# A change to a kernel

A Trainium2 kernel in raw Bass. Each change is traced through the code before it is run; then its result is given, and at the end why.

## The inputs

From the reference program:

~~~python
D_MODEL = 1024
BATCH = 1
SEQ = 256
DEPTH = 1
D_MIX = D_MODEL
RWKV_WIDTH = D_MIX // 2
RWKV_HEAD_DIM = 64
RWKV_HEADS = RWKV_WIDTH // RWKV_HEAD_DIM
DECAY_LORA = 64
ICLR_LORA = 64
GATE_LORA = 128
GLA_V_WIDTH = D_MIX - RWKV_WIDTH
GLA_HEADS = 4
GLA_DV = GLA_V_WIDTH // GLA_HEADS
GLA_DK = GLA_DV // 2
GLA_K_WIDTH = GLA_HEADS * GLA_DK
GLA_GATE_LORA = 16
GLA_TAU = 16.0
GLA_CHUNK = 16
N_GROUPS = 4
EXPERTS_PER_GROUP = 8
N_EXPERTS = N_GROUPS * EXPERTS_PER_GROUP
TOP_K = 2
D_EXPERT = 512
MOE_BLOCK = 128
RMS_EPS = 1e-6
RWKV_GN_EPS = 64e-5
RWKV_SPLITS = (RWKV_WIDTH, RWKV_WIDTH, RWKV_WIDTH, DECAY_LORA, DECAY_LORA, ICLR_LORA, ICLR_LORA, GATE_LORA)
GLA_SPLITS = (GLA_K_WIDTH, GLA_K_WIDTH, GLA_V_WIDTH, GLA_GATE_LORA, GLA_GATE_LORA, GLA_V_WIDTH)
RWKV_COLS = sum(RWKV_SPLITS)
D_IN_PROJ = RWKV_COLS + sum(GLA_SPLITS)
DEPTH_2 = 2
N_EVEN = (DEPTH_2 + 1) // 2
N_ODD = DEPTH_2 // 2
Q_BLOCK = 128
EPS = 1e-6
SB_HEADS = 8
SB_HEAD_DIM = 64
MLA_HEADS = 8
def setup_inputs(seed=0):
    out = dict(first_inputs(seed))
    for name, value in second_inputs(seed + 1).items():
        if name != "x":
            out[name + "_2"] = value
    return out
def setup_inputs(seed=0):
    import zlib
    import numpy as np
    out = dict(_drawn_inputs(seed))
    spreads = {}
    factors = {'rw_ln_b': 4.122,
     'moe_b_coarse': 3.5,
     'moe_b_fine': 3.016,
     'att_q_latent_norm_2': 5.425,
     'att_kv_latent_norm_2': 3.754,
     'att_q_norm_2': 3.385,
     'att_k_norm_2': 4.162,
     'ssm_norm_2': 42.958,
     'ssm_a_re_2': 200.0,
     'dffn_norm_2': 5.68,
     'moe_norm_2': 4.348,
     'ssm_a_im_2': 2.9,
     'ssm_log_dt_2': 2.913,
     'ssm_b_re_2': 2.863,
     'ssm_b_im_2': 3.255,
     'ssm_c_re_2': 2.995,
     'ssm_c_im_2': 2.827}
    for name, (base, spread) in spreads.items():
        noise = np.random.default_rng([zlib.crc32(name.encode()), seed]).standard_normal(out[name].shape)
        drawn = base * np.exp(spread * noise) if base else spread * noise
        out[name] = jnp.asarray(drawn.astype(out[name].dtype))
    for name, factor in factors.items():
        out[name] = (out[name] * factor).astype(out[name].dtype)
    return out
~~~

## The kernel

This version passes the check below. Parts that the changes do not touch are left out, as marked.

~~~python
from contextlib import ExitStack
import numpy as np
import concourse.bass as bass
from concourse import mybir
F32 = mybir.dt.float32
ALU = mybir.AluOpType
ACT = mybir.ActivationFunctionType
AXX = mybir.AxisListType.X
P = 128
T = 256
TT = T // P
D = 1024
KT = D // P
CH = 64
NCH = T // CH
HD = 64
NH = 8
HP = NH // 2
NLEV = 6
DIRS = 2
W = NH * HD
EXPM = float(np.exp(np.float32(-0.5)))
# ... lines 23 to 32 left out
MR, MN, MQK = 32, 64, 96
N_E1, F1 = 32, 512
N_E2, F2 = 8, 3584
FC = 512
NFC = F2 // FC
CAP = P
HALF = CAP // 2
QUART = CAP // 4
THIRDS = 3 * QUART
ROOM = (CAP, THIRDS, THIRDS) + (HALF,) * 5
WIDE = sum(w > HALF for w in ROOM)
# ... lines 44 to 78 left out
    k["reset"] = np.concatenate([np.tile(t % CH != 0, (P, 1)), np.tile(t % CH != CH - 1, (P, 1))], 1)
# ... lines 80 to 85 left out
    half = MR // 2
# ... lines 87 to 100 left out
        self.banks, self.filled, self.emptied = banks, filled, emptied
        self.at, n = {}, 0
# ... lines 103 to 108 left out
    def claim(self, pe, n):
        if n >= len(self.banks):
            pe.wait_ge(self.emptied, n - len(self.banks) + 1)
        return self.bank(n)
# ... lines 113 to 115 left out
    def landed(self, eng, n):
        eng.wait_ge(self.emptied, n + 1)
class Own:
    def __init__(self, eng, sem):
        self.eng, self.sem, self.n = eng, sem, 0
    def __call__(self, ins):
        ins.then_inc(self.sem, 1)
        self.n += 1
        return self.n
    def settle(self):
        if self.n:
            self.eng.wait_ge(self.sem, self.n)
def block_kernel(nc, a, out):
    ctx = ExitStack()
    with ctx:
        def sb(name, shape, dt=F32, stack=None):
            return (stack or ctx).enter_context(nc.sbuf_tensor(name, shape, dt))
        def sem(name):
            return ctx.enter_context(nc.semaphore(name))
# ... lines 135 to 139 left out
        hT = sb("hT", [P, KT, T])
        st = sb("st", [P, 96])
        slot = [sb(f"slot{i}", [P, KT, FC]) for i in range(3)]
        def pcol(name, i=0, n=1):
            o = PAR[name][0] + i
            return par[:, o:o + n]
# ... lines 146 to 148 left out
        def cst(name, i=0, n=None):
            o, m = C0[name]
            n = m if n is None else n
            return con[:, o + i * n:o + i * n + n]
        ident = cst("ident")
        psum = [ctx.enter_context(nc.psum_tensor(f"ps{i}", [P, 512], F32)) for i in range(8)]
# ... lines 155 to 176 left out
        rw = ExitStack()
# ... lines 178 to 180 left out
        AR = sb("AR", [P, 4, TT, 2, P], stack=rw)
        BK = sb("BK", [P, 2, 4, T], stack=rw)
        BKh = sb("BKh", [P, 2, 4, T], stack=rw)
        Rf = sb("Rf", [P, TT, 4, P], stack=rw)
        GT = sb("GT", [P, NCH, 4, HD], stack=rw)
        Hc = sb("Hc", [P, NCH, 4, HD], stack=rw)
        S = sb("S", [P, NCH, 4, HD], stack=rw)
        kds = sb("kds", [P, 4, T], stack=rw)
        Vt = sb("Vt", [P, TT, W], stack=rw)
        sca = sb("sca", [P, 3, 4 * T], stack=rw)
        kk = sb("kk", [P, 4, T], stack=rw)
        w2 = sb("w2", [P, W], stack=rw)
        a2 = sb("a2", [P, W], stack=rw)
        pT = sb("pT", [P, 15, T], stack=rw)
        raw = sb("raw", [P, 2, 2, T + 2], stack=rw)
        g2 = raw[:, 0].rearrange("p a b -> p (a b)")[:, 0:W]
        both = xn[:, 0, 0:2 * T].rearrange("p (a b) -> p a b", a=2)
# ... lines 198 to 209 stand in the diff
        sqkT = sb("sqkT", [P, 8, T], stack=att)
        sV = sb("sV", [P, TT, W], stack=att)
# ... lines 212 to 296 left out
        v_filled, v_emptied = sem("v_filled"), sem("v_emptied")
        s_filled, s_emptied = sem("s_filled"), sem("s_emptied")
        dve_own, act_own = sem("dve_own"), sem("act_own")
        meansq = sem("meansq")
# ... lines 301 to 309 left out
        shifted = sem("shifted")
        gate_in = sem("gate_in")
        lora_act = sem("lora_act")
        kk_sq = sem("kk_sq")
# ... lines 314 to 319 stand in the diff
        heads_ready = sem("heads_ready")
        stick_filled, stick_emptied = sem("stick_filled"), sem("stick_emptied")
# ... lines 322 to 351 left out
        inv_at = {}
# ... lines 353 to 358 left out
        V = Ring(psum[0:4], v_filled, v_emptied, [
# ... lines 360 to 362 left out
            + [(f"rw{d}_{n}", c) for d in range(DIRS) for n, c in (("l", 8), ("inv", len(inv_at)), ("g", 2), ("r", 2), ("o", 2), ("s", 2), ("y", 2))]
            + [("bonus", 1), ("gate", 2), ("mixT", 4), ("wout", 4), ("ln2", 4), ("route1", 1), ("rank1", 1),
               ("att", 4), ("lat", 2), ("q_up", 4), ("kv_up", 4), ("wout2", 4),
               ("dffn", 4), ("ffn", 4 * NFC), ("ssm", 4), ("u", 2), ("glu", 4),
# ... lines 367 to 374 stand in the diff
        sticks = Ring(psum[0:2], stick_filled, stick_emptied, [(f"{n}{p}", 2) for p in range(HP) for n in ("z", "sums")])
# ... lines 376 to 379 left out
        class Experts:
# ... lines 381 to 402 left out
            def walk(self, eng, expert):
                expert(0, 0, 2, True, False)
                base = 2 + self.first_len
# ... lines 406 to 433 left out
        class Mixed:
            def __init__(self):
# ... lines 436 to 442 left out
                half = [(k, c) for k in range(WIDE, N_E2) for c in range(NFC)]
# ... lines 444 to 468 left out
            def ends(self, n):
# ... lines 470 to 506 left out
        def rw_item(i):
            return S_.at["rw_k"] + i if i < 3 else S_.at["rw_rest"] + i - 3
# ... lines 509 to 536 left out
        ROOTS = ["ln1", "gla", "kk", "gn", "ln2", "halves", "lat", "heads", "dffn", "ssm", "moe"]
# ... lines 538 to 540 left out
        def _(sp):
            def load(name, src, ring=None, item=None):
                if isinstance(ring, Ring):
                    sp.wait_ge(ring.filled, item + 1)
                elif ring is not None:
                    sp.wait_ge(ring, item)
                i, n = loads[name]
                sp.dma_start(slot[i][:, 0:src.shape[1], 0:src.shape[2]], src).then_inc(slot_in[i], 16)
            sp.dma_start(x_sb[:], a["x"][0].rearrange("(t p) d -> p t d", p=P)).then_inc(x_in, 16)
            sp.dma_start(par[:], a["par"]).then_inc(first_in, 16)
            sp.dma_start(ident, a["con"][:, 0:P]).then_inc(first_in, 16)
# ... lines 552 to 558 left out
            load("g3", win(2), S_, S_.at["gl_qk"] + 1)
            load("r1", win(4), S_, S_.at["gl_v"] + 1)
            load("r0", win(3), S_, S_.at["gl_og"] + 1)
            sp.wait_ge(mixed, 1)
# ... lines 563 to 572 stand in the diff
                s = 3 * parity
                if vwait is not None:
# ... lines 575 to 623 left out
            sp.wait_ge(v_emptied, V.at["glu"] + 4)
# ... lines 625 to 655 left out
        def _(pe):
            def mm(o, l, r, start=True, stop=True):
                return nc.tensor.matmul(o, l, r, start=start, stop=stop)
# ... lines 659 to 699 left out
            for d in range(DIRS):
# ... lines 701 to 708 left out
                for t in range(TT):
                    for k in range(2):
                        q, tk = (2 * t + k) * P, slice(t * P, t * P + P)
# ... lines 712 to 764 left out
            def lora(d):
                lo = 64 * d
                for i, (wt, src) in enumerate(((w2, 12), (a2, 13))):
                    for j in range(2):
                        b = S_.claim(pe, S_.at[f"rw{d}_lora"] + 2 * i + j)
                        for k in range(2):
                            c = (2 * j + k) * P
                            last = mm(b[:, k * T:k * T + T], wt[lo:lo + 64, c:c + P], pT[lo:lo + 64, src, :])
                        last.then_inc(S_.filled, 1)
# ... lines 774 to 780 left out
            for j in range(2):
                b = V.claim(pe, V.at["kk"] + j)
                for k in range(2):
                    last = mm(b[:, k * T:k * T + T], cst("headones"), BK[:, 0, 2 * j + k, :])
# ... lines 785 to 830 stand in the diff
                    for h in range(NH):
                        for r in half:
# ... lines 833 to 835 left out
                for l in range(2, NLEV + 1):
# ... lines 837 to 842 left out
                    if l < NLEV:
                        for t in range(TT):
                            V.landed(pe, base + inv_at["w", l, t])
                            by_head(base + inv_at["x", l, t], t, XT, WM)
                    for t in range(TT):
# ... lines 848 to 861 stand in the diff
                        V.landed(pe, base + inv_at["mq", l])
# ... lines 863 to 901 left out
                for t in range(TT):
                    b = V.claim(pe, V.at[f"rw{d}_o"] + t)
                    for h in range(NH):
                        hc = slice(h * 64, h * 64 + 64)
                        for r in half:
# ... lines 907 to 912 stand in the diff
                    c0 = order[i + 1]
                    src = Hc[:, order[0]] if i == 0 else S[:, c0]
# ... lines 915 to 917 left out
                    for h in range(NH):
                        o = 64 * (h % 2)
# ... lines 920 to 925 stand in the diff
                    o = 64 * e
                    for g in order[1:]:
                        t, c = g // 2, g % 2
                        src = Hc[:, order[0]] if g == order[1] else S[:, g]
                        for k in range(4):
# ... lines 931 to 936 stand in the diff
                for k in range(4):
                    last = mm(b[:, t * NH + 2 * k:t * NH + 2 * k + 2], kds[:, k, t * P:t * P + P],
                              cst("headones")[:, 0:128:64])
# ... lines 940 to 942 left out
            for t in range(TT):
                b = V.claim(pe, V.at["gate"] + t)
                mm(b[:, :], pT[:, 14, t * P:t * P + P], g2[:, :]).then_inc(V.filled, 1)
# ... lines 946 to 1367 left out
            def values(t):
                project(S_.claim(pe, S_.at[f"sv{t}"])[:, :], arrived(pe, "a2"), t, 0, 512).then_inc(S_.filled, 1)
# ... lines 1370 to 1522 left out
        def _(act):
            own = Own(act, act_own)
            def f(o, i, func, bias=0.0, scale=1.0, **k):
                return nc.scalar.activation(o, i, func, bias=bias, scale=scale, **k)
            def root(name, o, i):
                act.wait_ge(meansq, ROOTS.index(name) + 1)
                f(o, i, ACT.Sqrt).then_inc(rooted, 1)
# ... lines 1530 to 1548 left out
            for d in range(DIRS):
                end = 0 if d else CH - 1
# ... lines 1551 to 1556 left out
                f(gPc[:, d, :], cend, ACT.Exp, scale=1 / 16).then_inc(gl_val, 1)
# ... lines 1558 to 1566 left out
            def rw_raw(i):
                m = 2 if RW_ORDER[i] < 7 else 1
                if i < 2:
                    act.wait_ge(raw_clear, 1)
                else:
                    act.wait_ge(shifted, i - 1)
                b = S_.take(act, rw_item(i))
                f(raw[:, i % 2, 0:m, 1:T + 1], b[:, 0:m * T].rearrange("p (a b) -> p a b", a=m), ACT.Copy
                  ).then_inc(S_.emptied, 1)
            def rates(d):
                for i, name in enumerate(("w0", "a0")):
                    for j in range(2):
# ... lines 1579 to 1587 stand in the diff
            f(pT[:, 12, :], pT[:, 12, :], ACT.Tanh).then_inc(lora_act, 1)
# ... lines 1589 to 1614 stand in the diff
                    empty(n + 1, (BKt[:, t, 0, :], whole, 1.0))
                    empty(n + 2, (BKt[:, t, 1, :], whole, 1.0))
# ... lines 1617 to 1624 stand in the diff
                    for g in range(2):
                        empty(S_.at[f"rw{d}_tam"] + 2 * t + g,
# ... lines 1627 to 1640 left out
            def gathered(x):
                def one(i, k, base, first, last):
                    at = {n: j for j, n in enumerate(x.items(first, last))}
                    ph = x.phase(k, first)
                    for c in range(x.nfc):
                        act.wait_ge(x.x_filled, base + at[f"gate{c}"] + 1)
                        if not (first and c == 0):
                            up = at[f"up{c - 1}"] if c else x.back[f"up{x.nfc - 1}"]
                            act.wait_ge(x.x_emptied, base + up + 1)
# ... lines 1650 to 1653 left out
            for t in range(TT):
                f(lg[:, t, 0:4], lg[:, t, 0:4], ACT.Exp, bias=st[:, 10 + t:11 + t], accum_out=st[:, 12 + t:13 + t])
                f(wexp[:, t, :], lm[:, t, :], ACT.Exp, bias=st[:, 14 + t:15 + t])
                f(st[:, 18 + t:19 + t], top[:, t, 1:2], ACT.Exp, bias=st[:, 14 + t:15 + t]).then_inc(logit_exp, 1)
            def quads(x):
                m, ring = quads1, quads1.ring
                for e in range(N_E1):
                    b = ring.take(act, ring.at["hid", e])
                    act.sem_inc(gate_read, 1)
                    act.sem_inc(gu_read, 1)
# ... lines 1664 to 1669 left out
                    act.sem_inc(down_read, 1)
# ... lines 1671 to 1714 left out
            for hp in range(HP):
                act.wait_ge(w_arg, hp + 1)
                f(wT, la, ACT.Exp).then_inc(w_exp, 1)
# ... lines 1718 to 1727 left out
            f(p16(0), pcol("ldt", 0, 16), ACT.Exp).then_inc(s5_val, 1)
# ... lines 1729 to 1738 left out
            for t in range(TT):
                for c in range(2):
# ... lines 1741 to 1744 left out
                    f(gsig, b[:, :], ACT.Sigmoid).then_inc(S_.emptied, 1)
            root("moe", st[:, 4:6], st[:, 2:4])
            act.wait_ge(logit_max, 2)
            for t in range(TT):
                f(wexp[:, t, 0:8], lm[:, t, 0:8], ACT.Exp, bias=st[:, 14 + t:15 + t])
                f(st[:, 18 + t:19 + t], top[:, t, 1:2], ACT.Exp, bias=st[:, 14 + t:15 + t]).then_inc(logit_exp, 1)
            def packed(x):
                m, ring = mix2, mix2.ring
                for n, (k, c) in enumerate(m.seq):
                    rows_ = slice(0, ROOM[k])
                    if m.wide(k):
                        act.wait_ge(m.gate_filled, m.gates_before(n) + 1)
                        src = psum[7]
                    else:
                        src = ring.take(act, ring.at["hid", n])
                    act.sem_inc(gate_read, 1)
                    if n:
                        ring.landed(act, ring.at["hid", n - 1])
                    f(sgx[rows_, :], src[rows_, :], ACT.Silu).then_inc(m.silu, 1)
                    if ROOM[k] == THIRDS:
                        b = ring.take(act, ring.at["hid", n])
                        f(part[:, 0, :], b[HALF:CAP, :], ACT.Copy).then_inc(m.up_copied, 1)
# ... lines 1767 to 1772 stand in the diff
                    pool.wait_ge(s5y.filled, i)
                for m in range(2):
                    nc.gpsimd.tensor_tensor(hsin[:, m], scanned[:, m],
                                            rot[:, 1, 2 * i + m, :].unsqueeze(1).to_broadcast([P, 2, T]),
                                            ALU.mult).then_inc(s5_hsin, 1)
        @block.vector
        def _(dve):
            own = Own(dve, dve_own)
            vec = nc.vector
            def tt(o, x, y, op):
                return vec.tensor_tensor(o, x, y, op)
            def ts(o, x, s1, op0, s2=None, op1=None):
                return vec.tensor_scalar(o, x, s1, s2, op0, op1) if op1 is not None else \
                    vec.tensor_scalar(o, x, s1, None, op0)
            def stt_(o, x, s, y, op0, op1):
                return vec.scalar_tensor_tensor(out=o, in0=x, scalar=s, in1=y, op0=op0, op1=op1)
            def do(ins):
                own(ins)
                own.settle()
            def signal(ins, s, value):
                ins.then_inc(s, 1)
                dve.wait_ge(s, value)
            def flat(x):
                return x.rearrange("p a b -> p (a b)")
            def spread(col, n):
                return col.unsqueeze(2).to_broadcast([col.shape[0], col.shape[1], n])
            def tiled(x, n):
                return x.unsqueeze(1).to_broadcast([x.shape[0], n, x.shape[1]])
            def rooted_(name):
                dve.wait_ge(rooted, ROOTS.index(name) + 1)
            def mean_square(name, i, o, n, eps):
                signal(ts(o, i, 1.0 / n, ALU.mult, eps, ALU.add), meansq, ROOTS.index(name) + 1)
            def norm(name, dst=None):
# ... lines 1806 to 1813 left out
                for t in range(TT):
                    ins = ts((dst or xn)[:, t, :], x_sb[:, t, :], st[:, 6 + t:7 + t], ALU.mult)
                    if t == 0 or dst is not None:
                        own(ins)
                if dst is None:
                    ins.then_inc(normed, 1)
# ... lines 1820 to 1855 left out
            for d in range(DIRS):
                way = slice(None, None, -1) if d else slice(None)
                end = 0 if d else CH - 1
                for k in range(2):
                    own(vec.tensor_tensor_scan(gc[:, d, k, way], cst("reset", d, T)[:, way],
                                               gz[:, d, k * T:k * T + T][:, way], 0.0, ALU.mult, ALU.add))
                own.settle()
                by_chunk = gc[:, d].rearrange("p k (c s) -> p (k c) s", s=CH)
                tt(gce[:, d].rearrange("p k (c s) -> p (k c) s", s=CH), spread(by_chunk[:, :, end], CH), by_chunk,
                   ALU.subtract).then_inc(gl_arg, 1)
            S_.landed(dve, S_.at["gl_qk"] + 1)
            for d in range(DIRS):
# ... lines 1868 to 1871 left out
                tt(flat(gKh[:, d]), gP[:, d, 2, :], flat(qkT[:, 2:4, :]), ALU.mult).then_inc(gl_ops, 1)
# ... lines 1873 to 1883 left out
            def states(d):
                order = list(range(NCH))[::1 - 2 * d]
                V.landed(dve, V.at[f"gl{d}_h"] + 1)
                do(vec.tensor_copy(gS[:, d, order[1]], gH[:, d, order[0]]))
                for i in (1, 2):
                    for k in range(2):
                        c = order[i]
                        ins = stt_(gS[:, d, order[i + 1], k, :], gS[:, d, c, k, :],
                                   gPc[:, d, k * NCH + c:k * NCH + c + 1], gH[:, d, c, k, :], ALU.mult, ALU.add)
                        if (i, k) == (2, 1):
                            ins.then_inc(gl_states, 1)
                        else:
                            own(ins)
                    own.settle()
# ... lines 1898 to 1925 left out
            def shift(i):
                j = RW_ORDER[i]
                m = 2 if j < 7 else 1
                S_.landed(dve, rw_item(i))
                x = raw[:, i % 2]
                own(tt(both[:, 0:m, :], x[:, 0:m, 0:T], x[:, 0:m, 2:T + 2], ALU.add))
                for k in range(m):
                    c = 2 * j + k
                    own(ts(pT[:, c, :], x[:, k, 1:T + 1], mus[:, 0, c:c + 1], ALU.mult))
                own.settle()
                for k in range(m):
                    c = 2 * j + k
                    ins = stt_(pT[:, c, :], both[:, k, :], mus[:, 1, c:c + 1], pT[:, c, :], ALU.mult, ALU.add)
                    if k < m - 1:
                        own(ins)
                signal(ins, shifted, i + 1)
                own.settle()
            for i in range(3):
                shift(i)
            for k in range(4):
                own(ts(kk[:, k, :], pT[:, 4 + k, :], pcol("k_k", k), ALU.mult))
            own.settle()
            tt(BK[:, 0], kk[:, :, :], kk[:, :, :], ALU.mult).then_inc(kk_sq, 1)
# ... lines 1949 to 2001 stand in the diff
                    tt(o.rearrange("p h a b -> p h (a b)"), b[:, :].rearrange("p (h c) -> p h c", h=4),
                       tiled(cst("maskc", d, P), 4), ALU.mult).then_inc(V.emptied, 1)
                for t in range(TT):
                    n = V.at[f"rw{d}_l"] + 4 * t
                    for e in range(2):
                        b = V.take(dve, n + e)
                        tt(X[:, t, e:NH:2, :], b[:, 0:256].rearrange("p (h c) -> p h c", h=4),
                           tiled(cst(lev, 0, CH), 4), ALU.mult).then_inc(V.emptied, 1)
# ... lines 2010 to 2012 left out
                    own(tt(XT[:, t], LN[:, t, :, 0, :], tiled(cst(levt, 0, CH), NH), ALU.mult))
# ... lines 2014 to 2021 stand in the diff
                        b = V.take(dve, base + inv_at["w", l, t])
                        tt(WM[:, t], b[:, :].rearrange("p (h c) -> p h c", h=NH), tiled(cst(lev, l - 1, CH), NH),
                           ALU.mult).then_inc(V.emptied, 1)
                    for kind, o in (("x", X), ("xt", XT)):
                        if kind == "x" and l == NLEV:
                            continue
                        for t in range(TT):
                            n = base + inv_at[kind, l, t]
                            b = V.take(dve, n)
                            if l > 2:
                                V.landed(dve, base + inv_at[kind, l - 1, t])
                            tt(o[:, t], o[:, t], b[:, :].rearrange("p (h c) -> p h c", h=NH),
                               ALU.subtract).then_inc(V.emptied, 1)
# ... lines 2035 to 2040 stand in the diff
                    tt(o, b[:, :].rearrange("p (t w) -> p t w", t=TT), o, ALU.add).then_inc(V.emptied, 1)
                for c in range(2):
# ... lines 2043 to 2049 stand in the diff
                        tt(Yr[:, t, :], b[:, :], Yr[:, t, :], ALU.add).then_inc(V.emptied, 1)
                    else:
# ... lines 2052 to 2054 left out
                for i in range(2):
                    b = V.take(dve, V.at[f"rw{d}_s"] + i)
                    tt(S[:, order[i + 2]].rearrange("p a b -> p (a b)"), b[:, 0:256],
                       Hc[:, order[i + 1]].rearrange("p a b -> p (a b)"), ALU.add).then_inc(V.emptied, 1)
                for e in range(2):
                    b = V.take(dve, V.at[f"rw{d}_y"] + e)
                    for t in range(TT):
                        lo, hi = 0, P
                        if order[0] // 2 == t:
                            lo, hi = (0, 64) if order[0] % 2 else (64, P)
                        o = Yr[lo:hi, t, :].rearrange("p (k e c) -> p k e c", k=4, e=2)[:, :, e, :]
# ... lines 2066 to 2071 stand in the diff
            signal(vec.memset(st[:, 92:93], 0.0), kk_sq, 2)
            scr = BK[:, 0].rearrange("p a b -> p (a b)")
# ... lines 2074 to 2135 left out
            def unit_out(out_, sn, credit, weight):
# ... lines 2137 to 2144 left out
                dve.sem_inc(down_read, 1)
            def unit(hid, out_, n, sn, credit, silus, parity, weight):
                unit_hidden(hid, n, silus, parity, range(4))
                dve.sem_inc(gu_read, 1)
                dve.sem_inc(gate_read, 1)
                unit_out(out_, sn, credit, weight)
            def dense(x):
                dve.sem_inc(x.hid_emptied, 4)
                dve.sem_inc(x.out_emptied, 4)
# ... lines 2154 to 2166 left out
            def gathered(x):
                gain = "moe" if x is moe2 else "ln2"
                def choose(e, b):
                    for t in range(TT):
                        ins = ts(sel[:, b, t, :], cst("iota"), rank[:, t, bass.ds(e, 1)], ALU.is_equal)
                    ins.then_inc(x.sel_ready, 1)
                def take(n):
                    dve.wait_ge(x.x_filled, n + 1)
                def places(n, bank, b):
                    for j in range(2):
                        take(n + j)
                        for k in range(4):
                            c = 4 * j + k
                            ins = ts(xgT[:, b, c, :], psum[(bank + j) % 4][:, k * CAP:k * CAP + CAP], pcol(gain, c),
# ... lines 2181 to 2827 left out
~~~

## The check

Each version is built for the chip and then run in the instruction-level simulator with its race detector on. The run must end, and the outputs must be finite and agree with the reference within bounds. A version can fail by a data race, a semaphore race, a deadlock, NaN or inf, wrong values, a read of memory that it has not written, or a refusal by the build. The simulator fills memory that was never written with NaN and refuses most reads of bytes that still belong to an earlier tile.

## Change 1, to the kernel above

~~~diff
--- before.py
+++ after.py
@@ -198,12 +198,18 @@
         omka = sb("omka", [P, 4], stack=rw)
         mus = sb("mus", [P, 2, 15], stack=rw)
         bon = sb("bon", [P, TT, NH], stack=rw)
-        Pc = sb("Pc", [P, 4 * NCH], stack=rw)
+        Pc = sb("Pc", [P, DIRS, 4 * NCH], stack=rw)
         Yr = xn[:, :, 0:W]
         flat1 = slot[1][:].rearrange("p a b -> p (a b)")
         AM = flat1[:, 0:2048].rearrange("p (t h c) -> p t h c", t=TT, h=NH)
         BKt = flat1[:, 2048:4096].rearrange("p (t i w) -> p t i w", t=TT, i=2)
         X, XT, WM = [sca[:, i, :].rearrange("p (t h c) -> p t h c", t=TT, h=NH) for i in range(3)]
+        flat0, flat2, flath = [x[:].rearrange("p a b -> p (a b)") for x in (slot[0], slot[2], hT)]
+        ARd = (AR, flat0[:, 0:2048].rearrange("p (k t i c) -> p k t i c", k=4, t=TT, i=2))
+        BKd = (BK, flat0[:, 2048:4096].rearrange("p (i k t) -> p i k t", i=2, k=4))
+        BKhd = (BKh, flat2[:, 0:2048].rearrange("p (i k t) -> p i k t", i=2, k=4))
+        scad = ([sca[:, i, :] for i in range(3)], [flath[:, 0:1024], flath[:, 1024:2048], flat2[:, 2048:3072]])
+        kkn = Rf[:, :, :, :].rearrange("p a b c -> p (a b c)")
         rw.close()
         slot += [sb(f"slot{i}", [P, KT, FC]) for i in range(3, 6)]
         att = ExitStack()
@@ -314,6 +320,11 @@
         cum = sem("cum")
         cum_exp = sem("cum_exp")
         rw_ops = sem("rw_ops")
+        rw_summed = sem("rw_summed")
+        rw_kd = sem("rw_kd")
+        rw_side = sem("rw_side")
+        rw_ends = sem("rw_ends")
+        pool_own = sem("pool_own")
         inv_start = sem("inv_start")
         mixed = sem("mixed")
         lat_ready = sem("lat_ready")
@@ -367,8 +378,8 @@
                ("moe", 4), ("route2", 1), ("rank2", 1)])
         S_ = Ring(psum[4:8], s_filled, s_emptied, [
             ("gl_g", 1), ("gl_qk", 2), ("gl_v", 2), ("gl0_kt", 1), ("gl1_kt", 1), ("gl_og", 2),
-            ("rw_k", 3), ("rw0_lora", 4), ("rw_rest", 5), ("rw0_tr", 6), ("vt", 2), ("rw0_v", 2), ("rw0_tam", 4), ("rw0_h", 2)]
-            + [(f"rw1_{n}", c) for n, c in (("lora", 4), ("tr", 6), ("v", 2), ("tam", 4), ("h", 2))]
+            ("rw_k", 3), ("rw0_lora", 4), ("rw_rest", 5), ("rw0_tr", 6), ("vt", 2), ("rw1_lora", 4), ("rw0_v", 2), ("rw0_tam", 4), ("rw0_h", 2)]
+            + [(f"rw1_{n}", c) for n, c in (("tr", 6), ("v", 2), ("tam", 4), ("h", 2))]
             + [("lat", 2), ("sqk", 4), ("sv0", 1), ("headsT", 8), ("sv1", 1)]
             + [("pair", 4 * HP)]
             + [("ffn", 4 * NFC), ("glu", 4)])
@@ -563,10 +574,10 @@
             sp.dma_start(w2[:], a["w2"]).then_inc(lora_in, 16)
             sp.dma_start(a2[:], a["a2"]).then_inc(lora_in, 16)
             load("r2", win(5), S_, rw_item(2))
-            load("o0", a["w_out"][0], S_, rw_item(7))
-            load("o1", a["w_out"][1])
             sp.wait_ge(shifted, 8)
             sp.dma_start(g2, a["rw_g2"][0]).then_inc(gate_in, 16)
+            load("o0", a["w_out"][0], S_, S_.at["rw1_tr"] + 5)
+            load("o1", a["w_out"][1], v_emptied, V.at["rw1_r"] + 2)
             def flat_slot(i):
                 return slot[i][:].rearrange("p a b -> p (a b)")
             def unit(parity, gate, up, down, vwait, swait):
@@ -785,46 +796,42 @@
                 last.then_inc(V.filled, 1)
             for i in range(4, 8):
                 rw_project(i)
-            for d in range(DIRS):
-                order = list(range(NCH))[::1 - 2 * d]
-                if d:
-                    lora(d)
-                pe.wait_ge(rw_ops, d + 1)
-                half = [slice(64 * c, 64 * c + 64) for c in range(2)]
+            half = [slice(64 * c, 64 * c + 64) for c in range(2)]
+            def operands(d, t):
+                for j in range(3):
+                    b = S_.claim(pe, S_.at[f"rw{d}_tr"] + 3 * t + j)
+                    for k in range(4):
+                        src = ARd[d][:, k, t, 0, :] if j == 0 else BKhd[d][:, j - 1, k, t * P:t * P + P]
+                        last = nc.tensor.transpose(b[:, k * P:k * P + P], src, ident)
+                    last.then_inc(S_.filled, 1)
+            def products(d, n, t, e, i):
+                b = V.claim(pe, n)
+                for k in range(4):
+                    for c in range(2):
+                        tk = slice(t * P + 64 * c, t * P + 64 * c + 64)
+                        last = mm(b[half[c], k * P:k * P + P].rearrange("p (a b) -> p a b", a=2),
+                                  BKd[d][half[e], i, k, tk], ARd[d][half[e], k, t, :, half[c]])
+                last.then_inc(V.filled, 1)
+            def local(d, t):
+                n = V.at[f"rw{d}_l"] + 4 * t
+                for e in range(2):
+                    b = V.claim(pe, n + e)
+                    for k in range(4):
+                        for c in range(2):
+                            tk = slice(t * P + 64 * c, t * P + 64 * c + 64)
+                            last = mm(b[half[c], k * 64:k * 64 + 64], ARd[d][half[e], k, t, 0, half[c]],
+                                      BKd[d][half[e], 0, k, tk])
+                    last.then_inc(V.filled, 1)
+                for e in range(2):
+                    products(d, n + 2 + e, t, e, 0)
+            def values():
+                pe.wait_ge(shifted, 7)
                 for t in range(TT):
-                    for j in range(3):
-                        b = S_.claim(pe, S_.at[f"rw{d}_tr"] + 3 * t + j)
-                        for k in range(4):
-                            src = AR[:, k, t, 0, :] if j == 0 else BKh[:, j - 1, k, t * P:t * P + P]
-                            last = nc.tensor.transpose(b[:, k * P:k * P + P], src, ident)
-                        last.then_inc(S_.filled, 1)
-                if d == 0:
-                    pe.wait_ge(shifted, 8)
-                    for t in range(TT):
-                        b = S_.claim(pe, S_.at["vt"] + t)
-                        for k in range(4):
-                            last = nc.tensor.transpose(b[:, k * P:k * P + P], pT[:, 8 + k, t * P:t * P + P], ident)
-                        last.then_inc(S_.filled, 1)
-                def products(n, t, i):
-                    for e in range(2):
-                        b = V.claim(pe, n + e)
-                        for k in range(4):
-                            for c in range(2):
-                                tk = slice(t * P + 64 * c, t * P + 64 * c + 64)
-                                last = mm(b[half[c], k * P:k * P + P].rearrange("p (a b) -> p a b", a=2),
-                                          BK[half[e], i, k, tk], AR[half[e], k, t, :, half[c]])
-                        last.then_inc(V.filled, 1)
-                for t in range(TT):
-                    n = V.at[f"rw{d}_l"] + 4 * t
-                    for e in range(2):
-                        b = V.claim(pe, n + e)
-                        for k in range(4):
-                            for c in range(2):
-                                tk = slice(t * P + 64 * c, t * P + 64 * c + 64)
-                                last = mm(b[half[c], k * 64:k * 64 + 64], AR[half[e], k, t, 0, half[c]],
-                                          BK[half[e], 0, k, tk])
-                        last.then_inc(V.filled, 1)
-                    products(n + 2, t, 0)
+                    b = S_.claim(pe, S_.at["vt"] + t)
+                    for k in range(4):
+                        last = nc.tensor.transpose(b[:, k * P:k * P + P], pT[:, 8 + k, t * P:t * P + P], ident)
+                    last.then_inc(S_.filled, 1)
+            def solved(d):
                 base = V.at[f"rw{d}_inv"]
                 def by_head(n, t, left, right):
                     b = V.claim(pe, n)
@@ -848,14 +855,7 @@
                         V.landed(pe, base + inv_at["w", l, t])
                         by_head(base + inv_at["xt", l, t], t, WM, XT)
                     if l < NLEV:
-                        t, e = (l - 2) // 2, (l - 2) % 2
-                        b = V.claim(pe, base + inv_at["mq", l])
-                        for k in range(4):
-                            for c in range(2):
-                                tk = slice(t * P + 64 * c, t * P + 64 * c + 64)
-                                last = mm(b[half[c], k * P:k * P + P].rearrange("p (a b) -> p a b", a=2),
-                                          BK[half[e], 1, k, tk], AR[half[e], k, t, :, half[c]])
-                        last.then_inc(V.filled, 1)
+                        products(d, base + inv_at["mq", l], (l - 2) // 2, (l - 2) % 2, 1)
                     if l == NLEV - 1:
                         if d == 0:
                             S_.landed(pe, S_.at["vt"] + 1)
@@ -907,6 +907,8 @@
                             mm(b[r, hc], MQ[r, t, h, 1, :], Vt[r, t, hc], True, False)
                             last = mm(b[r, hc], LN[r, t, h, 1, :], TAM[r, t, h, 64:128], False, True)
                     last.then_inc(V.filled, 1)
+            def states(d, between):
+                order = list(range(NCH))[::1 - 2 * d]
                 S_.landed(pe, S_.at[f"rw{d}_h"] + 1)
                 V.landed(pe, V.at[f"rw{d}_g"] + 1)
                 for i in range(2):
@@ -920,6 +922,7 @@
                         last = mm(b[o:o + 64, (h // 2) * 64:(h // 2) * 64 + 64], GT[o:o + 64, c0, h // 2, :],
                                   src[o:o + 64, h // 2, :])
                     last.then_inc(V.filled, 1)
+                    between(i)
                 V.landed(pe, V.at[f"rw{d}_s"] + 1)
                 for e in range(2):
                     b = V.claim(pe, V.at[f"rw{d}_y"] + e)
@@ -931,6 +934,21 @@
                             last = mm(b[64 * c:64 * c + 64, t * 256 + k * 64:t * 256 + k * 64 + 64],
                                       Rf[o:o + 64, t, k, 64 * c:64 * c + 64], src[o:o + 64, k, :])
                     last.then_inc(V.filled, 1)
+            pe.wait_ge(rw_ops, 1)
+            for t in range(TT):
+                operands(0, t)
+            pe.wait_ge(rw_side, 1)
+            local(0, 0)
+            values()
+            local(0, 1)
+            lora(1)
+            solved(0)
+            pe.wait_ge(rw_side, 2)
+            states(0, lambda i: operands(1, i))
+            for t in range(TT):
+                local(1, t)
+            solved(1)
+            states(1, lambda i: None)
             pe.wait_ge(kk_sq, 2)
             b = V.claim(pe, V.at["bonus"])
             for t in range(TT):
@@ -1579,9 +1597,20 @@
                         b = S_.take(act, S_.at[f"rw{d}_lora"] + 2 * i + j)
                         for k in range(2):
                             c = 2 * j + k
-                            last = f(sca[:, i, c * T:c * T + T], b[:, k * T:k * T + T], ACT.Sigmoid,
+                            last = f(scad[d][i][:, c * T:c * T + T], b[:, k * T:k * T + T], ACT.Sigmoid,
                                      bias=pcol(name, 4 * d + c))
                         last.then_inc(S_.emptied, 1)
+            def decays(d):
+                act.wait_ge(cum, d + 1)
+                end = 0 if d else CH - 1
+                AR, BK, BKh, c = ARd[d], BKd[d], BKhd[d], scad[d][2]
+                f(BKh[:, 0, :, :], BKh[:, 1, :, :], ACT.Exp, scale=-EXPM)
+                f(BK[:, 0, :, :], c.rearrange("p (a b) -> p a b", a=4), ACT.Exp, scale=EXPM)
+                f(AR[:, :, :, 0, :], BK[:, 1, :, :].rearrange("p k (t c) -> p k t c", t=TT), ACT.Exp, scale=-EXPM)
+                f(AR[:, :, :, 1, :], c.rearrange("p (k t c) -> p k t c", k=4, t=TT), ACT.Exp, scale=-EXPM)
+                f(Pc[:, d, :].rearrange("p (g k) -> p k g", k=4),
+                  c.rearrange("p (k g s) -> p k g s", k=4, s=CH)[:, :, :, end], ACT.Exp,
+                  scale=-EXPM).then_inc(cum_exp, 1)
             rw_raw(0)
             rw_raw(1)
             act.wait_ge(shifted, 1)
@@ -1589,26 +1618,13 @@
             rw_raw(2)
             rates(0)
             rw_raw(3)
-            root("kk", sca[:, 2, :], sca[:, 2, :])
+            root("kk", kkn, kkn)
             rw_raw(4)
-            rw_raw(5)
+            decays(0)
+            for i in range(5, 8):
+                rw_raw(i)
+            by_head = lambda b: b[:, :].rearrange("p (h c) -> p h c", h=NH)
             for d in range(DIRS):
-                if d:
-                    rates(d)
-                act.wait_ge(cum, d + 1)
-                end = 0 if d else CH - 1
-                c4 = sca[:, 2, :].rearrange("p (k t c) -> p k t c", k=4, t=TT)
-                f(AR[:, :, :, 0, :], BK[:, 1, :, :].rearrange("p k (t c) -> p k t c", t=TT), ACT.Exp, scale=-EXPM)
-                f(AR[:, :, :, 1, :], c4, ACT.Exp, scale=-EXPM)
-                f(BK[:, 0, :, :].rearrange("p a b -> p (a b)"), sca[:, 2, :], ACT.Exp, scale=EXPM)
-                f(BKh[:, 0, :, :], BKh[:, 1, :, :], ACT.Exp, scale=-EXPM)
-                f(Pc[:, :].rearrange("p (g k) -> p k g", k=4),
-                  sca[:, 2, :].rearrange("p (k g s) -> p k g s", k=4, s=CH)[:, :, :, end], ACT.Exp,
-                  scale=-EXPM).then_inc(cum_exp, 1)
-                if d == 0:
-                    rw_raw(6)
-                    rw_raw(7)
-                by_head = lambda b: b[:, :].rearrange("p (h c) -> p h c", h=NH)
                 for t in range(TT):
                     n = S_.at[f"rw{d}_tr"] + 3 * t
                     empty(n, (AM[:, t, :, 0:64], by_head, 1.0))
@@ -1617,8 +1633,10 @@
                 if d == 0:
                     for t in range(TT):
                         empty(S_.at["vt"] + t, (Vt[:, t, :], whole, 1.0))
+                    rates(1)
                     act.wait_ge(shifted, 8)
                     f(pT[:, 14, :], pT[:, 14, :], ACT.Sigmoid).then_inc(lora_act, 1)
+                    decays(1)
                 for t in range(TT):
                     empty(S_.at[f"rw{d}_v"] + t, (AM[:, t, :, 64:128], by_head, 1.0))
                 for t in range(TT):
@@ -1767,6 +1785,61 @@
             either(act, moe2, True, dense, packed)
         @block.gpsimd
         def _(pool):
+            own = Own(pool, pool_own)
+            gps = nc.gpsimd
+            def mul(o, x, y):
+                return gps.tensor_tensor(o, x, y, ALU.mult)
+            def do(ins):
+                own(ins)
+                own.settle()
+            def keys(d, o):
+                a_ = scad[d][1].rearrange("p (k t) -> p k t", k=4)
+                for k in range(4):
+                    own(gps.tensor_scalar(o[:, k, :], a_[:, k, :], pcol("k_a", k), omka[:, k:k + 1], ALU.mult, ALU.add))
+                own.settle()
+                do(mul(o, o, pT[:, 4:8, :]))
+            by_four = lambda x: x.rearrange("p (k t) -> p k t", k=4)
+            by_tile = lambda x: x.rearrange("p k (t c) -> p k t c", t=TT)
+            ends = GT[:, :, :, :].rearrange("p g k c -> p (g k) c")
+            def end_decays(d):
+                gps.tensor_tensor(ends, cst("eye2").unsqueeze(1).to_broadcast([P, 4 * NCH, HD]),
+                                  Pc[:, d, :].unsqueeze(2).to_broadcast([P, 4 * NCH, HD]), ALU.mult).then_inc(rw_ends, 1)
+            S_.landed(pool, S_.at["rw0_lora"] + 3)
+            pool.wait_ge(shifted, 3)
+            keys(0, kds[:, :, :])
+            pool.wait_ge(cum_exp, 1)
+            mul(BKh[:, 1], BKh[:, 0], kds[:, :, :]).then_inc(rw_kd, 1)
+            mul(BK[:, 1], BK[:, 0], kds[:, :, :]).then_inc(rw_kd, 1)
+            pool.wait_ge(shifted, 5)
+            own(mul(AR[:, :, :, 1, :], AR[:, :, :, 1, :], by_tile(pT[:, 0:4, :])))
+            pool.wait_ge(rw_kd, 2)
+            own.settle()
+            pool.sem_inc(rw_side, 1)
+            end_decays(0)
+            pool.wait_ge(rw_summed, 8)
+            c, w, a_ = [by_four(x) for x in scad[1]][2], by_four(scad[1][0]), by_four(scad[1][1])
+            by_chunk = scad[1][2].rearrange("p (k s) -> p k s", s=CH)
+            own(gps.tensor_tensor(BKd[1][:, 1], c, w, ALU.subtract))
+            own(gps.tensor_tensor(BKhd[1][:, 1].rearrange("p k (g s) -> p (k g) s", s=CH),
+                                  by_chunk[:, :, 0].unsqueeze(2).to_broadcast([P, 4 * NCH, CH]), by_chunk, ALU.subtract))
+            own.settle()
+            pool.sem_inc(cum, 1)
+            keys(1, w)
+            own(gps.tensor_tensor(kds[:, :, :], kds[:, :, :], w, ALU.add))
+            pool.wait_ge(rw_ops, 1)
+            do(mul(a_, a_, kk[:, :, :]))
+            pool.wait_ge(cum_exp, 2)
+            own(mul(ARd[1][:, :, :, 0, :], ARd[1][:, :, :, 0, :], by_tile(kk[:, :, :])))
+            own(mul(ARd[1][:, :, :, 1, :], ARd[1][:, :, :, 1, :], by_tile(pT[:, 0:4, :])))
+            own(mul(BKd[1][:, 1], BKd[1][:, 0], w))
+            own(mul(BKhd[1][:, 1], BKhd[1][:, 0], w))
+            own.settle()
+            own(mul(BKd[1][:, 0], BKd[1][:, 0], a_))
+            own(mul(BKhd[1][:, 0], BKhd[1][:, 0], a_))
+            own.settle()
+            pool.sem_inc(rw_side, 1)
+            V.landed(pool, V.at["rw0_s"] + 1)
+            end_decays(1)
             for i in range(8):
                 rotated.landed(pool, rotated.at[i] + 1)
                 if i:
@@ -1949,53 +2022,42 @@
             shift(3)
             for j in range(2):
                 b = V.take(dve, V.at["kk"] + j)
-                ts(sca[:, 2, j * 512:j * 512 + 512], b[:, :], 1e-24, ALU.max).then_inc(V.emptied, 1)
-                V.landed(dve, V.at["kk"] + j)
-            signal(vec.memset(st[:, 93:94], 0.0), meansq, ROOTS.index("kk") + 1)
-            shift(4)
-            rooted_("kk")
-            do(vec.reciprocal(sca[:, 2, :], sca[:, 2, :]))
-            do(tt(flat(kk[:, :, :]), flat(kk[:, :, :]), sca[:, 2, :], ALU.mult))
-            shift(5)
-            for d in range(DIRS):
-                order = list(range(NCH))[::1 - 2 * d]
+                own(ts(kkn[:, j * 512:j * 512 + 512], b[:, :], 1e-24, ALU.max))
+            own.settle()
+            dve.sem_inc(V.emptied, 2)
+            dve.sem_inc(meansq, 1)
+            def sums(d):
                 way = slice(None, None, -1) if d else slice(None)
-                end = 0 if d else CH - 1
                 S_.landed(dve, S_.at[f"rw{d}_lora"] + 3)
                 for k in range(4):
                     c = slice(k * T, k * T + T)
-                    own(vec.tensor_tensor_scan(sca[:, 2, c][:, way], cst("reset", d, T)[:, way],
-                                               sca[:, 0, c][:, way], 0.0, ALU.mult, ALU.add))
-                own.settle()
-                own(tt(flat(BK[:, 1]), sca[:, 2, :], sca[:, 0, :], ALU.subtract))
-                own.settle()
-                by_chunk = sca[:, 2, :].rearrange("p (k s) -> p k s", s=CH)
-                signal(tt(flat(BKh[:, 1]).rearrange("p (k s) -> p k s", s=CH), spread(by_chunk[:, :, end], CH),
-                          by_chunk, ALU.subtract), cum, d + 1)
-                for k in range(4):
-                    c = slice(k * T, k * T + T)
-                    own(ts(sca[:, 0, c], sca[:, 1, c], pcol("k_a", k), ALU.mult, omka[:, k:k + 1], ALU.add))
-                own.settle()
-                own(tt(sca[:, 0, :], sca[:, 0, :], flat(pT[:, 4:8, :]), ALU.mult))
-                do(tt(sca[:, 1, :], sca[:, 1, :], flat(kk[:, :, :]), ALU.mult))
-                if d:
-                    do(tt(flat(kds), flat(kds), sca[:, 0, :], ALU.add))
-                else:
-                    do(vec.tensor_copy(flat(kds), sca[:, 0, :]))
-                dve.wait_ge(cum_exp, d + 1)
-                kk4 = kk[:, :, :].rearrange("p k (t c) -> p k t c", t=TT)
-                r4 = pT[:, 0:4, :].rearrange("p k (t c) -> p k t c", t=TT)
-                own(tt(AR[:, :, :, 0, :], AR[:, :, :, 0, :], kk4, ALU.mult))
-                own(tt(AR[:, :, :, 1, :], AR[:, :, :, 1, :], r4, ALU.mult))
-                own(tt(flat(BK[:, 1]), flat(BK[:, 0]), sca[:, 0, :], ALU.mult))
-                own(tt(flat(BKh[:, 1]), flat(BKh[:, 0]), sca[:, 0, :], ALU.mult))
-                own.settle()
-                own(tt(flat(BK[:, 0]), flat(BK[:, 0]), sca[:, 1, :], ALU.mult))
-                signal(tt(flat(BKh[:, 0]), flat(BKh[:, 0]), sca[:, 1, :], ALU.mult), rw_ops, d + 1)
-                own.settle()
-                if d == 0:
-                    shift(6)
-                    shift(7)
+                    ins = vec.tensor_tensor_scan(scad[d][2][:, c][:, way], cst("reset", d, T)[:, way],
+                                                 scad[d][0][:, c][:, way], 0.0, ALU.mult, ALU.add)
+                    ins.then_inc(rw_summed, 1)
+            sums(0)
+            dve.wait_ge(rw_summed, 4)
+            by_chunk = sca[:, 2, :].rearrange("p (k s) -> p k s", s=CH)
+            own(tt(flat(BK[:, 1]), sca[:, 2, :], sca[:, 0, :], ALU.subtract))
+            own(tt(flat(BKh[:, 1]).rearrange("p (k s) -> p k s", s=CH), spread(by_chunk[:, :, CH - 1], CH),
+                   by_chunk, ALU.subtract))
+            own.settle()
+            dve.sem_inc(cum, 1)
+            rooted_("kk")
+            do(vec.reciprocal(kkn, kkn))
+            do(tt(flat(kk[:, :, :]), flat(kk[:, :, :]), kkn, ALU.mult))
+            shift(4)
+            do(tt(sca[:, 1, :], sca[:, 1, :], flat(kk[:, :, :]), ALU.mult))
+            dve.wait_ge(cum_exp, 1)
+            own(tt(AR[:, :, :, 0, :], AR[:, :, :, 0, :], kk[:, :, :].rearrange("p k (t c) -> p k t c", t=TT), ALU.mult))
+            dve.wait_ge(rw_kd, 2)
+            own(tt(flat(BKh[:, 0]), flat(BKh[:, 0]), sca[:, 1, :], ALU.mult))
+            own(tt(flat(BK[:, 0]), flat(BK[:, 0]), sca[:, 1, :], ALU.mult))
+            own.settle()
+            dve.sem_inc(rw_ops, 1)
+            for i in range(5, 8):
+                shift(i)
+            for d in range(DIRS):
+                order = list(range(NCH))[::1 - 2 * d]
                 lev, levt = (("levb", "levf") if d else ("levf", "levb"))
                 def masked(n, o):
                     b = V.take(dve, n)
@@ -2014,8 +2076,8 @@
                     own(tt(X[:, t], tiled(cst("eye2"), NH), X[:, t], ALU.subtract))
                     own.settle()
                     signal(tt(XT[:, t], tiled(cst("eye2"), NH), XT[:, t], ALU.subtract), inv_start, 2 * d + t + 1)
-                by_chunk4 = GT[:, :, :, :].rearrange("p g k c -> p (g k) c")
-                own(tt(by_chunk4, tiled(cst("eye2"), 4 * NCH), spread(Pc[:, :], HD), ALU.mult))
+                if d == 0:
+                    sums(1)
                 base = V.at[f"rw{d}_inv"]
                 for l in range(2, NLEV + 1):
                     for t in range(TT):
@@ -2035,6 +2097,7 @@
                     if l < NLEV:
                         masked(base + inv_at["mq", l], MQ[:, (l - 2) // 2, (l - 2) % 2:NH:2])
                 own.settle()
+                dve.wait_ge(rw_ends, d + 1)
                 for c in range(2):
                     b = V.take(dve, V.at[f"rw{d}_g"] + c)
                     o = GT[:, c::2].rearrange("p t k c -> p t (k c)")
@@ -2043,7 +2106,7 @@
                     b = V.take(dve, V.at[f"rw{d}_r"] + c)
                     tk = slice(64 * c, 64 * c + 64)
                     tt(Rf[:, :, :, tk], b[:, :].rearrange("p (t k c) -> p t k c", t=TT, k=4),
-                       AR[:, :, :, 1, tk].rearrange("p k t c -> p t k c"), ALU.add).then_inc(V.emptied, 1)
+                       ARd[d][:, :, :, 1, tk].rearrange("p k t c -> p t k c"), ALU.add).then_inc(V.emptied, 1)
                 for t in range(TT):
                     b = V.take(dve, V.at[f"rw{d}_o"] + t)
                     if d:
@@ -2066,6 +2129,7 @@
                         last = tt(o, b[lo:hi, t * 256:t * 256 + 256].rearrange("p (k c) -> p k c", k=4), o, ALU.add)
                     last.then_inc(V.emptied, 1)
                 V.landed(dve, V.at[f"rw{d}_y"] + 1)
+            dve.wait_ge(rw_side, 2)
             for k in range(4):
                 own(stt_(kds[:, k, :], pT[:, k, :], pcol("r_k", k), kds[:, k, :], ALU.mult, ALU.mult))
             own.settle()
~~~

### Trace

1. Hunks in order.
 - Allocations: `Pc` gains a DIRS axis; views `ARd`, `BKd`, `BKhd`, `scad` put direction 1 in slot0, slot2 and hT; `kkn` is a view of Rf.
 - Semaphores: `rw_summed`, `rw_kd`, `rw_side`, `rw_ends`, `pool_own` are new.
 - Ring S_: `rw1_lora` moves ahead of `rw0_v`.
 - SP: the `o0` and `o1` loads move after the `g2` load, with new waits.
 - PE: the direction loop becomes operands, local, values, solved, states; `lora(1)` precedes `solved(0)`, and `operands(1, i)` goes inside `states(0)`.
 - ACT: `rates` writes `scad[d]`; `decays(d)` replaces the inline exponentials; `root("kk")` works on `kkn`.
 - Pool: a new program for keys, part of direction 0's products, all of direction 1's, and the GT diagonal.
 - DVE: `sums`, a shorter direction 0, no direction 1 preparation, new waits on `rw_ends` and `rw_side`.

2. Shapes and space. `Pc` goes from 16 to 32 floats per partition, 64 bytes more, which likely fits. A slot is KT * FC = 8 * 512 = 4096 floats. flat0 uses 0:2048 (4*2*2*128) and 2048:4096 (2*4*256), flat2 uses 0:2048 and 2048:3072, and hT has 8 * 256 = 2048, filled by two 1024 pieces. All fit. `kkn` has 2*4*128 = 1024 floats, as two 512-wide halves need. The Pool operands are SBUF only, so the PSUM ban for GpSimd is kept.

3. Does the S_ order agree on both sides? PE claims rw0_tr (6), vt (2), rw1_lora (4), then rw0_v inside `solved(0)`, and rw1_tr inside `states(0)` after rw0_h. ACT takes tr0, vt, `rates(1)`, rw0_v, tam, h, then tr for d = 1. The ring list matches. `between(i)` runs for i = 0 and 1, claiming t = 0 and t = 1, six items in order.

4. Can the wait chain close on itself? ACT's `decays(1)` waits `cum` at 2, which Pool gives after `rw_summed` 8. DVE issues `sums(1)` after the direction 0 masks, once rw1_lora has been emptied. PE issues `local(0, *)` and `lora(1)` before `solved(0)`, and ACT runs `rates(1)` before `decays(1)`. Pool's earlier waits are `cum_exp` 1, `shifted` 5 and its own `rw_kd`. Pool's `rw_side` 2 needs `rw_ops` 1 and `cum_exp` 2, neither of which needs `states(0)`. DVE's `rw_ends` 1 precedes all that on Pool. No cycle is visible.

5. `cum` has two incrementers: `dve.sem_inc(cum, 1)` and `pool.sem_inc(cum, 1)`. Could Pool's arrive first and satisfy ACT's wait for 1? Pool first waits `cum_exp` 1, which ACT raises only after passing `cum` 1. Pool's increment therefore follows both the DVE increment and that wait. `rw_summed`, `rw_kd` and `rw_ends` each have one incrementing engine. Closed.

6. Direction 1 storage. `rates(1)` writes hT; its items are filled by `lora(1)`, behind the last `rw_project` on PE, where matmuls complete in program order, so the projections have read hT and the slots. `sums(1)` writes flat2 only after `S_.landed` on rw1_lora. `o0` waits for rw1_tr + 5 and `o1` for two emptied rw1_r banks; the slot each load names is in left-out lines.

7. Direction 1 on Pool. `keys(1, w)` overwrites `scad[1][0]` after the scans have been counted by `rw_summed` 8 and the subtraction has settled. It reads `scad[1][1]`, and its last `do` settles before `mul(a_, a_, kk)` rewrites that buffer. The same engine performs both accesses and waits between them.

8. Direction 0 splits the same pair over two engines. Pool: `keys(0, kds[:, :, :])` contains `gps.tensor_scalar(o[:, k, :], a_[:, k, :], ...)` for k = 0..3, with `a_ = scad[0][1]`, that is all of `sca[:, 1, :]`. DVE, after `shift(4)`: `do(tt(sca[:, 1, :], sca[:, 1, :], flat(kk[:, :, :]), ALU.mult))`, in place over the same 1024 floats. What makes the DVE write wait for the four Pool reads?

9. Waits on DVE before that write: `V.take` of kk, `S_.landed` on rw0_lora + 3, `rw_summed` 4, `rooted_("kk")`, the `S_.landed` and `shifted` waits in `shift(4)`, and its own `settle`. `dve.wait_ge(cum_exp, 1)` and `dve.wait_ge(rw_kd, 2)` both stand after the write. None of the earlier ones is raised by Pool.

10. Could one of them depend on Pool through another engine? Pool's program begins with this block, and its first signal to anyone else is `.then_inc(rw_kd, 1)` on the BKh product, issued after `pool.wait_ge(cum_exp, 1)`; before it only `pool_own` moves, which Pool alone waits on. In the printed lines PE first waits on Pool at `pe.wait_ge(rw_side, 1)`, later than the projections that feed `shift(4)`. ACT's `root` and `rw_raw(4)` wait on `meansq`, `shifted` and S_ filled only. No path from the Pool reads to the DVE write exists.

11. Does the other direction order them? Pool starts `keys(0)` at rw0_lora emptied and `shifted` 3. DVE's write follows both, so Pool will likely have read earlier in time, yet nothing enforces it. The Trainium skill's big picture page says that engines are independent processors and that concurrent access without a semaphore is a real hazard. If Pool is late, it reads a times kk instead of a. In the earlier version both steps were on DVE, with `own.settle()` between them.

12. Remaining places. The DVE products on BK[:, 0] and BKh[:, 0] do wait for `rw_kd` 2, covering Pool's reads of them. PE reads AR after `rw_ops` 1 and `rw_side` 1. GT is rewritten by `end_decays(1)` only after rw0_s is emptied, when the last matmuls reading GT are done. The bonus on kds waits for `rw_side` 2. These close.

13. Weighing: space, ring order, deadlock and `cum` close on the printed lines. The unordered pair on `sca[:, 1, :]`, Pool read in `keys(0)` against DVE in-place write, remains on every schedule as a missing order, whatever values come out. The forecast is a data race reported on that buffer.

Verdict before the run: it fails with a data race (chance of passing: 7 in 100).

### Result

The version failed with a data race.

~~~text
RaceCondition: Single-core race (core 0)
WRITE(sca) without proper synchronization with prior op READ(sca) which is Pool instruction #6, but this WRITE is only synchronized with Pool instructions through #4.
Prior Instruction I-11178 :  PL TensorScalarPtr wait:S[shifted]>=3 out=[dt.float32@kds_set:[[1024, 128], [1, 256]]] in=[dt.float32@sca_set+1024:[[3072, 128], [1, 256]], dt.float32@par_set+43:[[150, 128], [1, 1]], dt.float32@omka_set:[[4, 128], [1, 1]]] op0=AluOpType.mult reverse0=False op1=AluOpType.add reverse1=False apply_transpose=False is_tensor_scalar_addr=False is_scalar_tensor_tensor=False is_tensor_tensor_scan=False negate_second_output=False  update:S[pool_own]++1
Current Instruction I-11459 : DVE TensorTensor wait:S[dve_own]>=61 out=[dt.float32@sca_set+1024:[[3072, 128], [1, 1024]]] in=[dt.float32@sca_set+1024:[[3072, 128], [1, 1024]], dt.float32@kk_set:[[1024, 128], [1, 1024]]] op=AluOpType.mult  update:S[dve_own]++1
~~~

## Trying a fix

Step 8 found this. Prior `I-11178`, Pool instruction #6, is the k = 0 read of `sca[:, 1, :]` in `keys(0)`; current `I-11459` is the DVE in-place write, synchronized with Pool only through #4. Moving that write behind the existing `rw_kd` wait covers all four reads.

~~~diff
--- before.py
+++ after.py
@@ -2047,8 +2047,8 @@
             do(tt(flat(kk[:, :, :]), flat(kk[:, :, :]), kkn, ALU.mult))
             shift(4)
-            do(tt(sca[:, 1, :], sca[:, 1, :], flat(kk[:, :, :]), ALU.mult))
             dve.wait_ge(cum_exp, 1)
             own(tt(AR[:, :, :, 0, :], AR[:, :, :, 0, :], kk[:, :, :].rearrange("p k (t c) -> p k t c", t=TT), ALU.mult))
             dve.wait_ge(rw_kd, 2)
+            do(tt(sca[:, 1, :], sca[:, 1, :], flat(kk[:, :, :]), ALU.mult))
             own(tt(flat(BKh[:, 0]), flat(BKh[:, 0]), sca[:, 1, :], ALU.mult))
             own(tt(flat(BK[:, 0]), flat(BK[:, 0]), sca[:, 1, :], ALU.mult))
~~~

Both `rw_kd` increments follow the settled `keys(0)`, so `rw_kd` 2 orders its reads before the write. `do` settles the product before BKh and BK use it. Pool reaches that count after `shifted` 3 and `cum_exp` 1, both independent of the moved line, so no cycle is added. Counts and space stay unchanged. The remaining risk is a fault this one hid, likely around the left-out slot assignments of `o0` and `o1`. Chance of passing: 77 in 100.

The patched version passed the check.

The run confirms that the patched version builds, ends and agrees with the reference; it was not run on a chip. The patch cures the fault: the DVE write now follows Pool's four settled reads. It gives up the overlap of that product with ACT's `decays(0)` and Pool's BKh and BK products, whereas the reads alone needed only the end of `keys(0)`.

## Why change 1 failed

The deciding rule is in the Trainium skill's big-picture page: engines run independently, and unsynchronised access to the same memory is a real hazard. Before the change both accesses sat on DVE with `own.settle()` between them; the change moved the reader to Pool and left the rewrite without a wait for the reads. A late Pool read on a chip would take a times kk instead of a. No run on a chip is shown.

The trace in hindsight. Steps 8 to 10 decided it. Step 1 is false in "no direction 1 preparation" for DVE: the four scans of `sums(1)` still run there. Step 4 is false in "Pool's earlier waits are `cum_exp` 1, `shifted` 5 and its own `rw_kd`": Pool also waits for rw0_lora + 3 emptied, `shifted` 3 and `pool_own`; the conclusion of no cycle is unaffected. Step 12 is false in "PE reads AR after `rw_ops` 1 and `rw_side` 1": `operands(0, t)` transposes `ARd[0][:, k, t, 0, :]` after `rw_ops` 1 alone, which suffices because DVE wrote that half and settled before `rw_ops`. Step 6 rested on left-out lines for which slot each load fills; the patched version settles that for the checker only. No second fault showed in the run.

To carry over. When a change moves one reader of a buffer to another engine and leaves a later write to that buffer behind, look for a wait on the writing engine, ahead of the write, that can be met only once the read has completed, directly or through another engine. A wait that stands after the write does not cover it.
